# A change to a kernel

A Trainium2 kernel in Tile. Each change is traced through the code before it is run; then its result is given, and at the end why.

## The inputs

From the reference program:

~~~python
D_MODEL = 1024
BATCH = 1
SEQ = 256
DEPTH = 1
GRID_W = 64
CTX_LEN = 256
N_HEADS = 8
HEAD_DIM = 64
ATT_W = N_HEADS * HEAD_DIM
WIN_H = 8
WIN_W = 16
POOL_WINDOWS = (2, 4, 8, 16)
POOL_GROUPS = 4
POOL_DIM = 128
POOL_W = POOL_GROUPS * POOL_DIM
PROJ_W = 3 * ATT_W + POOL_W + 2 * D_MODEL
SPLIT_POINTS = (ATT_W, 2 * ATT_W, 3 * ATT_W, 3 * ATT_W + POOL_W, 3 * ATT_W + POOL_W + D_MODEL)
N_GROUPS = 4
EXPERTS_PER_GROUP = 8
N_EXPERTS = N_GROUPS * EXPERTS_PER_GROUP
TOP_K_EXPERT = 2
D_EXPERT = 512
N_MOD = 6
DEEPNORM_ALPHA = (2.0 * DEPTH) ** 0.25
DEEPNORM_BETA = (8.0 * DEPTH) ** -0.25
LN_EPS = 1e-5
NEG_INF = -1e30
kernel_name = "hybrid_natten_pool_hmoe_dit"
~~~

The reference program's inputs, by name, type and shape:

~~~text
x: float32 [1, 256, 1024]
c: float32 [1, 1024]
ctx: float32 [1, 256, 1024]
c_ctx: float32 [1024]
ln_in_g: float32 [1024]
ln_in_b: float32 [1024]
w_mod: float32 [1, 1024, 6144]
b_mod: float32 [1, 6144]
w_in: float32 [1, 1024, 4096]
rpb: float32 [1, 8, 15, 31]
w_pool_grp: float32 [1, 4, 128, 128]
pool_scale: float32 [1, 512]
w_attn_proj: float32 [1, 512, 1024]
w_pool_proj: float32 [1, 512, 1024]
w_out: float32 [1, 1024, 1024]
ln1_g: float32 [1, 1024]
ln1_b: float32 [1, 1024]
w_router_group: float32 [1, 1024, 4]
b_router_group: float32 [1, 4]
w_router_expert: float32 [1, 1024, 32]
b_router_expert: float32 [1, 32]
w_expert_gate: float32 [1, 32, 1024, 512]
w_expert_up: float32 [1, 32, 1024, 512]
w_expert_down: float32 [1, 32, 512, 1024]
ln2_g: float32 [1, 1024]
ln2_b: float32 [1, 1024]
~~~

## The kernel

This version passes the check below. Parts that the changes do not touch are left out, as marked.

~~~python
from contextlib import ExitStack
import concourse.bass as bass
import concourse.tile as tile
from concourse import mybir
from concourse.bass import ds
from concourse._compat import with_exitstack
F32 = mybir.dt.float32
F32R = mybir.dt.float32r
BF = mybir.dt.bfloat16
I32 = mybir.dt.int32
AF = mybir.ActivationFunctionType
OP = mybir.AluOpType
AX = mybir.AxisListType
PSUM = bass.MemoryType.PSUM
D = 1024
KD = 8
T = 256
H = 8
NE = 32
FE = 512
CAP = 64
OV = 25
EG = 2
ALPHA = 2.0 ** 0.25
EPS = 1e-5
NEG = -1e30
WINS = (2, 4, 8, 16)
PIECES = ((0, 256, 512, 768, 1024), (0, 256, 512, 768, 1024))
@with_exitstack
def block_kernel(ctx, tc, x, cx, cols, rows, gate_bias, bands, w_mod, w_in, bias, w_grp, w_attn, w_pool, w_out,
                 w_rg, w_re, b_r, w_gate, w_up, w_down, out):
    nc = tc.nc
    P = 128
    keep = ctx.enter_context(tc.tile_pool(name="keep", bufs=1))
    longs = ExitStack()
    N = longs.enter_context(tc.tile_pool(name="N", bufs=1))
    ring = ctx.enter_context(tc.tile_pool(name="ring", bufs=8, side="right"))
    ps = ctx.enter_context(tc.tile_pool(name="ps", bufs=1, space=PSUM))
    V = nc.vector
    def acc(name):
        return ps.tile([P, 512], F32, tag="acc", bufs=4, name=name)
    def two(name):
        return ps.tile([P, 512], F32, tag="two", bufs=2, name=name)
    def tmpb(name):
        return ps.tile([P, 512], F32, tag="tmp", bufs=2, name=name)
    def big(shape, name):
        return ring.tile(shape, F32, tag="big", name=name)
    early = [True]
    def fx(ins):
        return tc.keep_in_program_order(ins) if early[0] else ins
    def split(hi, lo, src, low=None):
        fx(nc.scalar.copy(hi, src))
        fx((low or V).tensor_sub(lo, src, hi.bitcast(F32)))
    def mm3(o, ws, i0, ms, j0, start, stop):
        for n, (a, b) in enumerate(((0, 0), (0, 1), (1, 0))):
            nc.tensor.matmul(o, lhsT=ws[a][i0], rhs=ms[b][j0], start=start and n == 0, stop=stop and n == 2,
                             skip_group_check=True)
    def flat(t):
        return t.rearrange("p a b -> p (a b)")
    ALL = slice(None)
    colt = keep.tile([P, 84], F32, name="colt")
    nc.sync.dma_start(colt, cols)
    G_IN, B_IN, B_SH, B_SC, C_LAT, C_CTX, L1G, L1B, B_SH2, B_SC2, P_SC = range(0, 88, 8)
    ident = keep.tile([P, P], F32, name="ident")
    nc.gpsimd.memset(ident, 1.0)
    nc.gpsimd.affine_select(ident, ident, pattern=[[1, P]], compare_op=OP.is_equal, fill=0.0, base=0,
                            channel_multiplier=-1)
    epst = keep.tile([P, 1], F32, name="epst")
    nc.gpsimd.memset(epst, EPS)
    selc = N.tile([P, 2], F32, name="selc")
    nc.gpsimd.tensor_add(selc, ident[:, 0:2], ident[:, 32:34])
    nc.gpsimd.tensor_add(selc, selc, ident[:, 64:66])
    nc.gpsimd.tensor_add(selc, selc, ident[:, 96:98])
    ones = N.tile([P, P], F32, name="ones")
    nc.gpsimd.memset(ones, 1.0)
    onesb = N.tile([P, P], BF, name="onesb")
    nc.gpsimd.memset(onesb, 1.0)
    before = N.tile([P, P], BF, name="before")
    nc.gpsimd.affine_select(before, onesb, pattern=[[1, P]], compare_op=OP.is_gt, fill=0.0, base=0,
                            channel_multiplier=-1)
    iota = keep.tile([P, CAP], F32, name="iota")
    nc.gpsimd.iota(iota, pattern=[[1, CAP]], base=1, channel_multiplier=0, allow_small_or_imprecise_dtypes=True)
    zeros = N.tile([P, 256], F32, name="zeros")
    nc.gpsimd.memset(zeros, 0.0)
    rev = N.tile([P, NE], F32, name="rev")
    nc.gpsimd.iota(rev, pattern=[[-1, NE]], base=NE, channel_multiplier=0, allow_small_or_imprecise_dtypes=True)
    hrow = [N.tile([P, D], F32, name=f"hrow{i}") for i in range(2)]
    g2b = keep.tile([P, D], F32, name="g2b")
    sil = N.tile([P, KD, 32], F32, name="sil")
    kv = keep.tile([P, 8, 512], F32, tag="k16", name="kv")
    kT, vr = kv[:, 0:4, :], kv[:, 4:8, :]
    xbs = ExitStack()
    XB = xbs.enter_context(tc.tile_pool(name="XB", bufs=2))
    wss = ExitStack()
    W = wss.enter_context(tc.tile_pool(name="W", bufs=4))
    xas = ExitStack()
    XA = xas.enter_context(tc.tile_pool(name="XA", bufs=2))
    gts = ExitStack()
    G = gts.enter_context(tc.tile_pool(name="G", bufs=1))
    atts = ExitStack()
    Q = atts.enter_context(tc.tile_pool(name="Q", bufs=1))
    S1 = atts.enter_context(tc.tile_pool(name="S1", bufs=2))
    ctxs = ExitStack()
    C = ctxs.enter_context(tc.tile_pool(name="C", bufs=2))
    def x4(X, name, dt=F32):
        return X.tile([P, D], dt, tag="x4", bufs=2, name=name)
    def moments(src, name):
        st = keep.tile([P, 2, 6], F32, tag="st", bufs=2, name=name + "st")
        for i in range(2):
            V.bn_stats(st[:, i, :], src[i])
        mv = keep.tile([P, 4], F32, tag="mv", bufs=4, name=name + "mv")
        V.bn_aggr(mv[:, 0:2], flat(st))
        nc.scalar.activation(mv[:, 2:3], mv[:, 1:2], AF.Sqrt, bias=epst, scale=1.0)
        V.reciprocal(mv[:, 3:4], mv[:, 2:3])
        return mv
    def halves(t):
        return [t[:, 512 * j:512 * j + 512] for j in range(2)]
    V.memset(sil, 0.0)
    for j, c0 in enumerate((C_LAT, C_CTX)):
        with tc.high_priority():
            nc.scalar.activation(sil[:, :, j], colt[:, c0:c0 + 8], AF.Silu)
    mu4 = N.tile([P, 4], F32, name="mu4")
    with tc.high_priority():
        nc.scalar.activation(mu4[:, 0:1], epst, AF.Sqrt)
    w_in_k = w_in.rearrange("(k p) f -> p k f", p=P)
    w_mod_k = w_mod.rearrange("(k p) f -> p k f", p=P)
    wqs, wms = {}, {}
    def load_mod(k):
        wms[k] = big([P, KD, 2, P], f"wm{k}")
        for s in range(2):
            nc.sync.dma_start(wms[k][:, :, s, :], w_mod_k[:, :, D * s + P * k:D * s + P * k + P])
    def load_qk(k):
        if k % 2 == 0:
            wqs[k] = wqs[k + 1] = big([P, 2, D], f"wq{k}")
        nc.sync.dma_start(wqs[k][:, k % 2, :], w_in_k[:, k, 0:D])
    xn = []
    def load_x(i):
        t = x4((XA, XB)[i // 2], f"xn{i}")
        nc.sync.dma_start(t, (x if i < 2 else cx)[P * (i % 2):P * (i % 2) + P, :])
        xn.append(t)
    load_mod(0)
    for i in range(4):
        load_x(i)
    load_qk(0)
    def spread(i):
        st = keep.tile([P, 2, 6], F32, tag="st", bufs=2, name=f"x{i}st")
        for j, t in enumerate(halves(xn[i])):
            fx(V.bn_stats(st[:, j, :], t))
        mv = keep.tile([P, 4], F32, tag="mv", bufs=4, name=f"x{i}mv")
        fx(V.bn_aggr(mv[:, 0:2], flat(st)))
        fx(nc.scalar.activation(mv[:, 2:3], mv[:, 1:2], AF.Sqrt, bias=epst, scale=1.0))
        return mv
    def normalise(i, mv):
        fx(V.reciprocal(mv[:, 3:4], mv[:, 2:3]))
        if i % 2:
            fx(V.tensor_scalar(xn[i], xn[i], mv[:, 0:1], mv[:, 3:4], op0=OP.subtract, op1=OP.mult))
        else:
            fx(V.scalar_tensor_tensor(mv[:, 2:3], mv[:, 0:1], -1.0, mv[:, 3:4], op0=OP.mult, op1=OP.mult))
            fx(nc.scalar.activation(xn[i], xn[i], AF.Identity, bias=mv[:, 2:3], scale=mv[:, 3:4]))
    def wsplit(src, name, low=None):
        hi = W.tile([P, 512], F32R, tag="whi", name=name + "h")
        lo = W.tile([P, 512], F32R, tag="wlo", name=name + "l")
        split(hi, lo, src, low)
        return hi, lo
    hL = G.tile([P, 2, KD, 256], F32R, name="hL")
    hC = C.tile([P, 2, KD, 256], F32R, bufs=1, name="hC")
# ... lines 167 to 169 left out
    bst = Q.tile([P, H, 6, 64], F32, name="bst")
    qT = Q.tile([P, 4, 256], F32, name="qT")
    def modulation(k):
# ... lines 173 to 181 left out
        pms = C.tile([P, 2, P], F32, tag="pms", name=f"pms{k}")
        fx(V.tensor_copy(flat(pms), pm[:, 0:256]))
        return pm, pms
    def modulation_columns(k, pm, pms):
        for s in range(2):
            tc.keep_in_program_order(nc.tensor.matmul(pm[:, 256 + 2 * s:258 + 2 * s], lhsT=pms[:, s, :], rhs=selc, start=True, stop=True))
        mc = C.tile([P, 2, 2], F32, tag="mc", name=f"mc{k}")
        fx(V.tensor_scalar(mc[:, 0], pm[:, 256:258], colt[:, B_SH + k:B_SH + k + 1], None, op0=OP.add))
        fx(V.tensor_scalar(mc[:, 1], pm[:, 258:260], colt[:, B_SC + k:B_SC + k + 1], 1.0, op0=OP.add, op1=OP.add))
        sc = C.tile([P, 2, 2], F32, tag="sc", name=f"sc{k}")
        fx(V.scalar_tensor_tensor(sc[:, 0], mc[:, 1], colt[:, B_IN + k:B_IN + k + 1], mc[:, 0], op0=OP.mult,
                               op1=OP.add))
        fx(V.tensor_scalar(sc[:, 1], mc[:, 1], colt[:, G_IN + k:G_IN + k + 1], None, op0=OP.mult))
        return sc
    def turn_x(k, js):
        pt = tmpb(f"pt{k}{js[0]}")
        for i in range(2 * js[0], 2 * js[-1] + 2):
            nc.tensor.transpose(pt[:, P * i:P * i + P], xn[i][:, P * k:P * k + P], ident)
        return pt
    def modulate(k, sc, js, pt=None):
        pt = pt or turn_x(k, js)
        hm = C.tile([P, 512], F32, tag="hm", name=f"hm{k}{js[0]}")
        for j in js:
            hs = slice(256 * j, 256 * j + 256)
            fx(V.tensor_scalar(hm[:, hs], pt[:, hs], sc[:, 1, j:j + 1], sc[:, 0, j:j + 1], op0=OP.mult, op1=OP.add))
            split(hTs[j][0][:, k, :], hTs[j][1][:, k, :], hm[:, hs])
    def queries(k):
        ws = first.pop(0) if first else wsplit(wqs[k][:, k % 2, 0:512], f"wqs{k}")
        for m in range(4):
            mm3(qa[m // 2][:, 256 * (m % 2):256 * (m % 2) + 256], ws, (ALL, slice(P * m, P * m + P)),
                hTs[0], (ALL, k), k == 0 and m % 2 == 0, k == 7)
    def keys(k):
        ws = first.pop(0) if first else wsplit(wqs[k][:, k % 2, 512:1024], f"wks{k}")
        for m in range(4):
            for j in range(2):
                mm3(ka[m][:, 256 * j:256 * j + 256], ws, (ALL, slice(P * m, P * m + P)), hTs[j], (ALL, k),
                    k == 0 and j == 0, k == 7)
# ... lines 219 to 254 left out
    gin, bin_ = (N.tile([P, D], F32, tag=f"bc{i}", name=f"gb{i}") for i in range(2))
# ... lines 256 to 260 left out
    G2c = keep.tile([P, KD], F32, name="G2c")
    B2c = keep.tile([P, KD], F32, name="B2c")
    shc = N.tile([P, KD], F32, name="shc")
    scc = N.tile([P, KD], F32, name="scc")
    gbias = N.tile([P, 2, 256], F32, name="gbias")
# ... lines 266 to 268 left out
    def mod_sum(n, E=V):
# ... lines 270 to 272 left out
        if ms is None:
            ms = N.tile([P, 256], F32, tag="ms", bufs=2, name=f"ms{n}")
# ... lines 275 to 301 left out
        def cc(base):
            return colt[:, base + 2 * (n % 4):base + 2 * (n % 4) + 2]
# ... lines 304 to 310 left out
    def scores(n):
# ... lines 312 to 315 left out
        sb = S1.tile([P, 512], F32, tag="sb", bufs=4, name=f"sb{n}")
        mx = S1.tile([P, 8], F32, tag="mx", bufs=6, name=f"mx{n}")
# ... lines 318 to 325 left out
    def turn_p(n):
        sb = sbs.pop(n)
        pt = tmpb(f"ptt{n}")
        for j in range(4):
            nc.tensor.transpose(pt[:, P * j:P * j + P], sb[:, P * j:P * j + P], ident)
        t = S.tile([P, 4, P], F32, tag="pT", bufs=4, name=f"pT{n}")
        nc.scalar.copy(flat(t), pt)
        pTs[n] = t
# ... lines 334 to 336 left out
    g1b = N.tile([P, D], F32, tag="bc0", name="g1b")
# ... lines 338 to 353 left out
    S = scrs.enter_context(tc.tile_pool(name="S", bufs=2))
# ... lines 355 to 378 left out
    B = gts.enter_context(tc.tile_pool(name="B", bufs=1))
    ring2 = ctx.enter_context(tc.tile_pool(name="ring2", bufs=4, side="right"))
    wpa = keep.tile([P, 4, D], F32, tag="k16", name="wpa")
    band = big([P, 4, 2, 256], "band")
    nc.sync.dma_start(band, bands)
    ur = B.tile([P, 2, 512], F32, name="ur")
# ... lines 385 to 397 left out
    wgt = B.tile([P, 4, P], F32, name="wgt")
    nc.sync.dma_start(wgt, w_grp.rearrange("g i o -> i g o"))
    ypT = [x4(XB, f"ypT{i}", F32R).rearrange("p (k t) -> p k t", k=4) for i in range(2)]
    for g in range(4):
# ... lines 402 to 405 left out
        pd = B.tile([P, 256], F32, tag="pd", bufs=2, name=f"pd{g}")
# ... lines 407 to 409 left out
        py = B.tile([P, 256], F32, tag="pd", bufs=2, name=f"py{g}")
        nc.scalar.activation(py, pq[:, 0:256], AF.Copy, scale=colt[:, P_SC + g:P_SC + g + 1])
        split(ypT[0][:, g, :], ypT[1][:, g, :], py)
    sg = [ring2.tile([P, KD, 256], F32, tag="big2", name=f"sg{b}") for b in range(2)]
# ... lines 414 to 430 left out
    ring3 = ctx.enter_context(tc.tile_pool(name="ring3", bufs=3, side="right"))
    for b, w in enumerate((w_attn, w_pool)):
# ... lines 433 to 447 left out
        if b == 0:
            xas.close()
            ring5 = ctx.enter_context(tc.tile_pool(name="ring5", bufs=1, side="right"))
        if b == 1:
            mT = keep.tile([P, 2, KD, 256], F32R, tag="k16", name="mT")
# ... lines 453 to 473 left out
    rw = N.tile([P, D], F32, tag="bc1", name="rw")
# ... lines 475 to 481 left out
    gb = N.tile([P, 72], F32, name="gb")
    for i, t in enumerate((GW, BW)):
        V.tensor_reduce(gb[:, 36 * i:36 * i + 36], t.rearrange("p k e -> p e k"), axis=AX.X, op=OP.add)
    brow = N.tile([1, 36], F32, name="brow")
# ... lines 486 to 489 left out
    gbs = N.tile([P, 72], F32, name="gbs")
# ... lines 491 to 495 left out
    rst = [N.tile([P, 2, 6], F32, name=f"rst{i}") for i in range(2)]
    def logits(j, i):
        for k in range(4):
            nc.tensor.matmul(pls[i][:, 0:36], lhsT=rT[j][:, k, P * i:P * i + P], rhs=GW[:, 4 * j + k, :],
                             start=j == 0 and k == 0, stop=j == 1 and k == 3)
    for j in range(2):
        cs = slice(512 * j, 512 * j + 512)
        oa = [acc(f"oa{i}{j}") for i in range(2)]
        todo = []
        for k in range(KD):
# ... lines 506 to 516 left out
            else:
                todo.append((k, ws))
        for i in range(2):
            ts = slice(P * i, P * i + P)
            for k, ws in todo:
                mm3(oa[i], mT2, (ALL, k, ts), ws, (ALL, ALL), False, k == 7)
            h = hrow[i][:, cs]
            V.scalar_tensor_tensor(h, h, ALPHA, oa[i], op0=OP.mult, op1=OP.add)
            V.bn_stats(rst[i][:, j, :], h)
            pt = tmpb(f"pth{i}{j}")
            hv = h.rearrange("p (a q b) -> p a b q", a=2, b=2)
            for k in range(4):
                nc.tensor.transpose(pt[:, P * k:P * k + P], hv[:, k // 2, k % 2, :], ident)
            nc.scalar.copy(rT[j][:, :, ts], pt.rearrange("p (a b) -> p a b", a=4))
        if j == 0:
            for i in range(2):
                logits(0, i)
    wss.close()
    ring4 = ctx.enter_context(tc.tile_pool(name="ring4", bufs=2, side="right"))
# ... lines 536 to 539 left out
    ring6 = ctx.enter_context(tc.tile_pool(name="ring6", bufs=1, side="right"))
    lg = N.tile([P, 2, 36], F32, name="lg")
    hx = keep.tile([P, 2, 2, KD, P], F32R, tag="k16", name="hx")
    for i in range(2):
        mv = N.tile([P, 5], F32, name=f"rmv{i}")
        V.bn_aggr(mv[:, 0:2], flat(rst[i]))
        nc.scalar.activation(mv[:, 2:3], mv[:, 1:2], AF.Sqrt, bias=epst, scale=1.0)
        V.reciprocal(mv[:, 3:4], mv[:, 2:3])
        V.tensor_scalar(mv[:, 4:5], mv[:, 3:4], -1.0, None, op0=OP.mult)
        mvs.append(mv)
    for i in range(2):
        V.scalar_tensor_tensor(lg[:, i, :], gbs[:, 0:36], mvs[i][:, 0:1], pls[i][:, 0:36], op0=OP.mult, op1=OP.subtract)
        V.scalar_tensor_tensor(lg[:, i, :], lg[:, i, :], mvs[i][:, 4:5], gbs[:, 36:72], op0=OP.mult, op1=OP.add)
    for i in range(2):
        hv = [hx[:, a, i].rearrange("p (a b) q -> p a b q", a=4) for a in range(2)]
        z = N.tile([P, D], F32, tag=f"bc{i}", name=f"z{i}")
# ... lines 556 to 558 left out
        zv = z.rearrange("p (a q b) -> p a b q", a=4, b=2)
        n = 4 if i == 0 else 2
        nc.gpsimd.tensor_sub(hv[1][:, 0:n], zv[:, 0:n], hv[0][:, 0:n].bitcast(F32))
        if n < 4:
            rest = (hv[1][:, n:4], zv[:, n:4], hv[0][:, n:4].bitcast(F32))
    def rt(shape, name):
        return N.tile(shape, F32, name=name)
    def kt(shape, name):
        return keep.tile(shape, F32, name=name)
    def bc(a, n):
        return a.unsqueeze(2).to_broadcast([P, 2, n])
    def ttr(o, a, b, op, m):
        V.tensor_tensor_reduce(o, a, b, 1.0, -3.0e38, op, OP.max, m)
    g2 = []
    for j in range(2):
        pb = acc(f"pg{j}")
        for n, ms in sums[2 * j:2 * j + 2]:
            tc.keep_in_program_order(nc.tensor.matmul(pb[:, 256 * (n % 2):256 * (n % 2) + 256], lhsT=ones, rhs=ms, start=True, stop=True))
        g2.append(pb)
    warm = two("warm")
    for _ in range(3):
        tc.keep_in_program_order(nc.tensor.matmul(warm[0:36], lhsT=lg[:, 1, :], rhs=hrow[1][:, 0:512], start=True, stop=True))
    gm = rt([P, 2], "gm")
    V.tensor_reduce(gm, lg[:, :, 0:4], axis=AX.X, op=OP.max)
    g4 = rt([P, 2, 4], "g4")
    gx = rt([P, 2], "gx")
# ... lines 585 to 589 left out
    se = [rt([P, 2, NE], f"se{j}") for j in range(2)]
    mm = rt([P, 2, 2], "mm")
    for i in range(2):
        ttr(se[0][:, i].rearrange("p (g e) -> p g e", g=4), lg[:, i, 4:36].rearrange("p (g e) -> p g e", g=4),
            g4[:, i, :].unsqueeze(2).to_broadcast([P, 4, 8]), OP.add, mm[:, i, 0:1])
    eq = [rt([P, 2, NE], f"eq{j}") for j in range(2)]
    oh = [kt([P, 2, NE], f"oh{j}") for j in range(2)]
    ox = rt([P, 2, 2], "ox")
    asg = N.tile([P, 2, NE], BF, name="asg")
    for j in range(2):
        V.tensor_tensor(eq[j], se[j], bc(mm[:, :, j], NE), op=OP.is_equal)
        for i in range(2):
            ttr(eq[j][:, i], eq[j][:, i], rev, OP.mult, ox[:, i, j:j + 1])
        for i in range(2):
            if j == 0:
                V.tensor_scalar(oh[0][:, i], eq[0][:, i], ox[:, i, 0:1], -3.0e38, op0=OP.is_equal, op1=OP.mult)
            else:
                V.scalar_tensor_tensor(asg[:, i], eq[1][:, i], ox[:, i, 1:2], oh[0][:, i], op0=OP.is_equal,
                                       op1=OP.add)
        if j == 0:
            for i in range(2):
                ttr(se[1][:, i], se[0][:, i], oh[0][:, i], OP.add, mm[:, i, 1:2])
            for i in range(2):
                V.tensor_scalar(oh[0][:, i], eq[0][:, i], ox[:, i, 0:1], None, op0=OP.is_equal)
    for i in range(2):
        V.tensor_scalar(oh[1][:, i], eq[1][:, i], ox[:, i, 1:2], None, op0=OP.is_equal)
    E = nc.gpsimd
# ... lines 617 to 622 left out
    ee = kt([P, 2], "ee")
    E.tensor_sub(ee, mm[:, :, 1], mm[:, :, 0])
    nc.scalar.activation(ee, ee, AF.Exp)
    for j in range(2):
        nc.scalar.copy(g2b[:, 512 * j:512 * j + 512], g2[j])
    dn = kt([P, 2], "dn")
    E.tensor_mul(dn, ee, gs[:, :, 0])
# ... lines 630 to 633 left out
    comb = keep.tile([P, 2, NE], F32, name="comb")
    E.tensor_mul(comb, oh[0], bc(pw[:, :, 0], NE))
    E.tensor_mul(oh[1], oh[1], bc(pw[:, :, 1], NE))
    E.tensor_add(comb, comb, oh[1])
    pos = keep.tile([P, 2, NE], F32, name="pos")
    for i in range(2):
        pl = tmpb(f"pc_{i}")
        if i == 1:
            nc.tensor.matmul(pl[:, 0:NE], lhsT=onesb, rhs=asg[:, 0, :], start=True, stop=False)
        nc.tensor.matmul(pl[:, 0:NE], lhsT=before, rhs=asg[:, i, :], start=i == 0, stop=True)
        V.scalar_tensor_tensor(pos[:, i, :], pl[:, 0:NE], 1.0, asg[:, i, :], op0=OP.add, op1=OP.mult)
    pl = tmpb("pcnt")
    for i in range(2):
        nc.tensor.matmul(pl[:, 0:NE], lhsT=onesb, rhs=asg[:, i, :], start=i == 0, stop=i == 1)
    cnt = keep.tile([P, 1], I32, name="cnt")
    V.tensor_reduce(cnt, pl[:, 0:NE], axis=AX.X, op=OP.max)
    longs.close()
    M = ctx.enter_context(tc.tile_pool(name="M", bufs=2))
    ring7 = ctx.enter_context(tc.tile_pool(name="ring7", bufs=1, side="right"))
    pinned = [False]
    def pin(ins):
        return tc.keep_in_program_order(ins) if pinned[0] else ins
    def mm(*a, **k):
        return pin(nc.tensor.matmul(*a, **k))
    def tr(*a):
        return pin(nc.tensor.transpose(*a))
    def dispatch(n, posv, combv, io, tag):
        w = n * CAP
        OH = keep.tile([P, 2, EG * CAP], F32R, tag="OH", name="OH" + tag)[:, :, 0:w]
        OG = M.tile([P, 2, w], F32, tag="OG", name="OG" + tag)
        for i in range(2):
            o = OH[:, i, :].rearrange("p (e s) -> p e s", e=n)
            V.tensor_tensor(o, io.unsqueeze(1).to_broadcast([P, n, CAP]),
                            posv[:, i, :].unsqueeze(2).to_broadcast([P, n, CAP]), op=OP.is_equal)
        if tag == "d0":
            tc.keep_in_program_order(V.tensor_sub(*rest))
        xg = M.tile([P, KD, w], F32, tag="xg", name="xg" + tag)
        def step(k2):
            pd = tmpb("pd" + tag + str(k2))
            for kk in range(2):
                k = 2 * k2 + kk
                for a in range(4):
                    mm(pd[:, w * kk:w * kk + w], lhsT=hx[:, a % 2, a // 2, k, :],
                                     rhs=OH[:, a // 2, :], start=a == 0, stop=a == 3)
            for kk in range(2):
                k = 2 * k2 + kk
                src = pd[:, w * kk:w * kk + w]
                if kk:
                    nc.scalar.activation(xg[:, k, :], src, AF.Identity, bias=B2c[:, k:k + 1], scale=G2c[:, k:k + 1])
                else:
                    V.tensor_scalar(xg[:, k, :], src, G2c[:, k:k + 1], B2c[:, k:k + 1], op0=OP.mult, op1=OP.add)
            for i in range(2 if k2 == 3 else 0):
                o = OH[:, i, :].rearrange("p (e s) -> p e s", e=n)
                ins = V.tensor_tensor(OG[:, i, :].rearrange("p (e s) -> p e s", e=n), o.bitcast(F32),
                                      combv[:, i, :].unsqueeze(2).to_broadcast([P, n, CAP]), op=OP.mult)
                if tag == "d0":
                    tc.keep_in_program_order(ins)
        return xg, OG, step
    def gate_up(xg, c0, wgu, tag, mid=None):
        gu = two("gu" + tag).rearrange("p (a b) -> p a b", a=2)
        for k in range(KD):
            if mid:
                mid(k)
            w = wgu(k)
            for f in range(2):
                mm(gu[64 * f:64 * f + 64], lhsT=xg[:, k, c0:c0 + CAP],
                                 rhs=w[:, :, 256 * f:256 * f + 256], start=k == 0, stop=k == 7)
        si = M.tile([P, 256], F32, tag="si", bufs=1, name="si" + tag)
        nc.scalar.activation(si, gu[:, 0, :], AF.Silu)
        V.tensor_mul(si, gu[:, 1, :], si)
        return si
    def turn(si, tag):
        pt = tmpb("pat" + tag)
        for m in range(2):
            tr(pt[:, P * m:P * m + P], si[:, P * m:P * m + P], ident)
        aT = M.tile([P, 2, 2, CAP], F32, tag="aT", bufs=2, name="aT" + tag)
        nc.scalar.copy(aT.rearrange("p a b c -> p (a b c)"), pt[:, 0:256])
        return aT
    def down(aT, wd, ypt, par, tag):
        y = tmpb("y" + tag)
        for f in range(4):
            w = wd(f)
            for d in range(2):
                mm(y[64 * d:64 * d + 64], lhsT=aT[:, f % 2, f // 2, :],
                                 rhs=w[:, 512 * d:512 * d + 512], start=f == 0, stop=f == 3)
        yp = ypt()
        for d in range(2):
            V.tensor_mul(yp[64 * par:64 * par + 64, 512 * d:512 * d + 512], y[64 * d:64 * d + 64],
                         g2b[64 * d:64 * d + 64, 512 * d:512 * d + 512])
        return yp
    def spread_back(OG, c0, n, tag):
        po = tmpb("pot" + tag)
        for i in range(2):
            tr(po[0:n, P * i:P * i + P], OG[:, i, c0:c0 + n], ident)
        OT = M.tile([P, 256], F32, tag="OT", bufs=1, name="OT" + tag)
        V.tensor_copy(OT[0:n], po[0:n, 0:256])
        return OT
    r1, r2, r3, r4 = (ring, "big"), (ring2, "big2"), (ring3, "big3"), (ring4, "big4")
    order = [r2] * 2 + [r3] * 3 + [r1] * 4 + [r2] * 2 + [r1] * 4 + [r4] * 2 + [(ring6, "big6"), (ring7, "big7")]
    order.insert(5, (ring5, "big5"))
    slot = [0]
    def wtile(shape, name):
        r, t = order[slot[0] % 20]
        slot[0] += 1
        return r.tile(shape, F32, tag=t, name=name)
    def load_gate_up(e):
        ts = []
        for q in range(4):
            t = wtile([P, 2, 2, 512], f"wgu{e}_{q}")
            for s, w in enumerate((w_gate, w_up)):
                nc.sync.dma_start(t[:, s], w[e].rearrange("(a p b) f -> a p b f", a=4, b=2)[q])
            ts.append(t)
        return lambda k: ts[k // 2][:, :, k % 2, :]
    def load_down(e):
        ts = []
        for q in range(2):
            t = wtile([P, 2, D], f"wd{e}_{q}")
            wk = w_down[e].rearrange("(k p) f -> p k f", p=P)
            nc.sync.dma_start(t, wk[:, 2 * q:2 * q + 2, :])
            ts.append(t)
        return lambda f: ts[f // 2][:, f % 2, :]
    ya = [[acc(f"ya{i}{d}") for d in range(2)] for i in range(2)]
    def group(e0, n):
        es = slice(e0, e0 + n)
        return dispatch(n, pos[:, :, es], comb[:, :, es], iota, f"d{e0}")
    def overflow():
        with tc.For_i(0, NE, 1) as ev:
            pe = M.tile([P, 2, 2], F32, tag="pe", bufs=1, name="pe")
            V.tensor_copy(pe[:, 0, :].unsqueeze(2), pos[:, :, ds(ev, 1)])
            V.tensor_copy(pe[:, 1, :].unsqueeze(2), comb[:, :, ds(ev, 1)])
            def wgu(k):
                t = M.tile([P, 2, 512], F32, tag="yp", bufs=1, name=f"owg{k}")
                for s, w in enumerate((w_gate, w_up)):
                    nc.gpsimd.dma_start(t[:, s:s + 1, :],
                                      w[ds(ev, 1)].rearrange("o (a p b) f -> p (o a) b f", a=4, b=2)[:, k // 2, k % 2:k % 2 + 1, :])
                return t
            def wd(f):
                t = M.tile([P, 1, D], F32, tag="yp", bufs=1, name=f"owd{f}")
                nc.gpsimd.dma_start(t, w_down[ds(ev, 1)].rearrange("o (k p) f -> p (o k) f", p=P)[:, f:f + 1, :])
                return t[:, 0, :]
            for b in range(1, T // CAP):
                io = M.tile([P, CAP], F32, tag="io", bufs=1, name=f"io{b}")
                V.tensor_scalar(io, iota, float(CAP * b), None, op0=OP.add)
                xg, OG, step = dispatch(1, pe[:, 0, :].unsqueeze(2), pe[:, 1, :].unsqueeze(2), io, f"o{b}")
                si = gate_up(xg, 0, wgu, f"o{b}", lambda k: k % 2 or step(k // 2))
                yp = down(turn(si, f"o{b}"), wd, lambda: M.tile([P, D], F32, tag="yp", bufs=1, name=f"ypo{b}"), 0, f"o{b}")
                OT = spread_back(OG, 0, CAP, f"o{b}")
                for i in range(2):
                    for d in range(2):
                        cs = slice(512 * d, 512 * d + 512)
                        po = tmpb(f"po{b}{i}{d}")
                        mm(po, lhsT=OT[0:CAP, P * i:P * i + P], rhs=yp[0:CAP, cs], start=True,
                                         stop=True)
                        V.tensor_add(res[:, i, cs], res[:, i, cs], po)
    def two_rows(i, name):
        r, t = wtile([P, 2, D], name + "r"), wtile([P, 2, D], name)
        nc.sync.dma_start(r[0:1], rows[:, D * i:D * i + 2 * D])
        for j in range(2):
            for d in range(2):
                c = slice(512 * d, 512 * d + 512)
                nc.gpsimd.partition_broadcast(t[:, j, c], r[0:1, j, c])
        return t
    def first_residual():
        r = wtile([P, 2, D], "res")
        l1 = two_rows(2, "l1")
        for i in range(2):
            o = r[:, i]
            a, b = (hx[:, j, i].rearrange("p (a b) q -> p a b q", a=4).bitcast(F32) for j in range(2))
            V.tensor_add(o.rearrange("p (a q b) -> p a b q", a=4, b=2), a, b)
            V.scalar_tensor_tensor(o, o, ALPHA, l1[:, 0], op0=OP.mult, op1=OP.mult)
            V.scalar_tensor_tensor(o, l1[:, 1], ALPHA, o, op0=OP.mult, op1=OP.add)
        return r
    parts = sorted(((i, a, b) for i in range(2) for a, b in zip(PIECES[i], PIECES[i][1:])),
                   key=lambda t: (t[1] // 256 + t[0] * 1.5, t[1]))
    loaded, groups, acts, outs = {}, {}, {}, {}
    def last_two(e):
        for i in range(2):
            loaded[e + i] = (load_gate_up(e + i), {})
        for i, a, b in parts:
            wds = loaded[e + i][1]
            if a % 512 == 0:
                wds[a // 512] = wtile([P, 4, 512], f"wd{e + i}_{a // 512}")
            nc.sync.dma_start(wds[a // 512][:, :, a % 512:a % 512 + b - a],
                              w_down[e + i].rearrange("(k p) f -> p k f", p=P)[:, :, a:b])
    def load_ahead(e):
        if e < NE - 2:
            loaded[e] = (load_gate_up(e), load_down(e))
        elif e == NE - 2:
            last_two(e)
    def start_pair(e):
        if e % 2 == 0:
            OG = groups[e // 2][1]
            outs[e // 2] = (spread_back(OG, 0, 2 * CAP, f"e{e}"), M.tile([P, D], F32, tag="yp", bufs=1, name=f"yp{e}"))
    def finish(e):
        down(acts[e], loaded[e][1], lambda: outs[e // 2][1], e % 2, f"e{e}")
    def gather_pair(e, ids=((0, 0), (0, 1), (1, 0), (1, 1))):
        OT, yp = outs[e // 2]
        for i, d in ids:
            mm(ya[i][d], lhsT=OT[:, P * i:P * i + P], rhs=yp[:, 512 * d:512 * d + 512], start=e < 2,
               stop=e >= NE - 2)
    load_ahead(0)
    load_ahead(1)
    groups[0] = group(0, EG)
    acts_in = {}
    PIN = 28
    def prepare(g):
        if g not in groups and 2 * g < NE:
            groups[g] = group(EG * g, EG)
            return list(range(4))
        return []
    def old_work(e):
        acts[e] = turn(acts_in.pop(e), f"e{e}")
        start_pair(e)
        finish(e)
        if e % 2:
            gather_pair(e)
    for e in range(NE):
        if e == OV - 1:
            res = first_residual()
        load_ahead(e + 2)
        if e == NE - 4:
            l2 = two_rows(4, "l2")
        last = e >= NE - 2
        pinned[0] = e < 2 or e >= PIN
        todo = prepare(e // 2 + 1) if e % 2 and e >= PIN else []
        g = e // 2
        def mid(k):
            if e == 0 and k % 2 == 0:
                for k2 in ((0, 1), (2,), (3,), ())[k // 2]:
                    groups[0][2](k2)
            if e < PIN or e == PIN:
                if e - 1 in acts_in and k == (2 if e == 1 else 1):
                    acts[e - 1] = turn(acts_in.pop(e - 1), f"e{e - 1}")
                    mine.append(e - 1)
                if mine and k == (3 if e == 1 else 2):
                    start_pair(e - 1)
                    finish(e - 1)
                    if e % 2 == 0:
                        gather_pair(e - 1)
                    mine.clear()
            if todo and k in (2, 4):
                groups[g + 1][2](todo.pop(0))
            if e == NE - 1 and k == 2:
                acts[e - 1] = turn(acts_in.pop(e - 1), f"e{e - 1}")
                start_pair(e - 1)
        mine = []
        if e % 2 == 0 and e:
            for k2 in prepare(g):
                groups[g][2](k2)
        si = gate_up(groups[g][0], CAP * (e % 2), loaded[e][0], f"e{e}", mid)
        acts_in[e] = si
        if e < PIN:
            if e == OV:
                old_work(e)
            if e % 2 == 1 and e != OV and e + 1 < NE:
                for k2 in prepare(g + 1):
                    groups[g + 1][2](k2)
        elif e == NE - 2:
            if PIN < e:
                gather_pair(e - 1)
        elif e == NE - 1:
            acts_in[e] = si
        else:
            late = e % 2 == 0 and e != PIN and e != OV + 1
            if late:
                gather_pair(e - 1, ((0, 0), (0, 1), (1, 0)))
            if todo:
                groups[g + 1][2](todo.pop(0))
            acts[e] = turn(acts_in.pop(e), f"e{e}")
            start_pair(e)
            if late:
                gather_pair(e - 1, ((1, 1),))
            if todo:
                groups[g + 1][2](todo.pop(0))
            finish(e)
            if e == OV:
                gather_pair(e)
        if e == OV:
            most = nc.values_load(cnt[0:1, 0:1], min_val=0, max_val=T)
            with tc.If(most > CAP):
                was, pinned[0] = pinned[0], False
                overflow()
                pinned[0] = was
        if e == OV + 1:
            for i in range(2):
                for d in range(2):
                    mm(ya[i][d], lhsT=ident, rhs=res[:, i, 512 * d:512 * d + 512], start=False,
                                     stop=False)
    OT, yp = outs[NE // 2 - 1]
    fx = tc.keep_in_program_order
    stats = [M.tile([P, 2, 6], F32, name=f"fst{i}", bufs=1) for i in range(2)]
    def piece(n, e, c, w):
        y = (two, tmpb)[n // 2 % 2](f"yl{n}")
        wd = loaded[NE - 2 + e][1][c // 512]
        for f in range(4):
            for d in range(2):
                o = c % 512 + w * d
                mm(y[64 * d:64 * d + 64, 0:w], lhsT=acts[NE - 2 + e][:, f % 2, f // 2, :], rhs=wd[:, f, o:o + w],
                   start=f == 0, stop=f == 3)
        for d in range(2):
            o = slice(c + w * d, c + w * d + w)
            fx(V.tensor_mul(yp[64 * e:64 * e + 64, o], y[64 * d:64 * d + 64, 0:w], g2b[64 * d:64 * d + 64, o]))
    def gather(c0, c1):
        for i in range(2):
            t = ya[i][c0 // 512]
            mm(t[:, c0 % 512:c0 % 512 + c1 - c0], lhsT=OT[:, P * i:P * i + P], rhs=yp[:, c0:c1], start=False,
               stop=c1 % 512 == 0)
            if c1 % 512 == 0:
                fx(V.bn_stats(stats[i][:, c0 // 512, :], t))
    ready = []
    for n, (i, a, b) in enumerate(parts):
        piece(n, i, a, (b - a) // 2)
        if n == 0:
            acts[NE - 1] = turn(acts_in.pop(NE - 1), f"e{NE - 1}")
        while ready:
            gather(*ready.pop(0))
        if i:
            ready.append((a, b))
    gather(*ready.pop(0))
    l2g, l2b = l2[:, 0], l2[:, 1]
    fin = keep.tile([P, 2, D], F32, tag="k16", name="fin")
    mvs = []
    for i in range(2):
        mv = M.tile([P, 5], F32, name=f"fmv{i}", bufs=1)
        fx(V.bn_aggr(mv[:, 0:2], flat(stats[i])))
        nc.scalar.activation(mv[:, 2:3], mv[:, 1:2], AF.Sqrt, bias=epst, scale=1.0)
        mvs.append(mv)
    def first(i, d):
        cs = slice(512 * d, 512 * d + 512)
        fx(V.scalar_tensor_tensor(fin[:, i, cs], ya[i][d], mvs[i][:, 0:1], l2g[:, cs], op0=OP.subtract, op1=OP.mult))
    def second(i, d):
        cs = slice(512 * d, 512 * d + 512)
        f = fin[:, i, cs]
        if i == 0:
            fx(nc.scalar.activation(f, f, AF.Copy, scale=mvs[i][:, 3:4]))
            fx(nc.gpsimd.tensor_add(f, f, l2b[:, cs]))
        else:
            fx(V.scalar_tensor_tensor(f, f, mvs[i][:, 3:4], l2b[:, cs], op0=OP.mult, op1=OP.add))
    def write(i, d):
        cs = slice(512 * d, 512 * d + 512)
        fx(nc.sync.dma_start(out[P * i:P * i + P, cs], fin[:, i, cs]))
    for i in range(2):
        for d in range(2):
            first(i, d)
            if d == 0:
                fx(V.reciprocal(mvs[i][:, 3:4], mvs[i][:, 2:3]))
            if i == 0:
                second(i, d)
# ... lines 982 to 986 left out
def kernel(**inputs):
# ... lines 988 to 991 left out
    def col(v):
        return np.asarray(v).reshape(-1, 128).T
    def pair(v):
        return np.asarray(v).reshape(4, 128, 2).transpose(1, 0, 2).reshape(128, 8)
# ... lines 996 to 999 left out
    arrays["cols"] = np.concatenate(
        [col(a["ln_in_g"]), col(a["ln_in_b"]), col(b_mod[0:1024]), col(b_mod[1024:2048]), col(a["c"][0]),
         col(a["c_ctx"]), pair(a["ln1_g"][0]), pair(a["ln1_b"][0]), pair(b_mod[3072:4096]), pair(b_mod[4096:5120]),
         col(a["pool_scale"][0])], axis=1)
    arrays["rows"] = np.concatenate(
        [a["ln_in_g"], a["ln_in_b"], a["ln1_g"][0], a["ln1_b"][0], a["ln2_g"][0], a["ln2_b"][0]])[None]
    arrays["gate_bias"] = np.stack([b_mod[2048:3072].reshape(4, 256), b_mod[5120:6144].reshape(4, 256)], axis=1)
    s, t = np.arange(256)[:, None], np.arange(256)[None, :]
    bands = []
    for w in WINS:
        lo, hi = np.maximum(t - w // 2, 0), np.minimum(t + w // 2, 256)
        bands.append(((s >= lo) & (s < hi)) / np.float32(hi - lo) - (s == t))
    arrays["bands"] = np.stack(bands).astype(np.float32).reshape(4, 2, 128, 256).transpose(2, 0, 1, 3)
    arrays["w_mod"] = a["w_mod"][0]
# ... lines 1014 to 1023 left out
    for n in ("w_expert_gate", "w_expert_up", "w_expert_down"):
        arrays[n] = a[n][0]
    nc = bacc.Bacc("TRN2", target_bir_lowering=False, num_devices=1)
    feed, args = {}, []
    for n, v in arrays.items():
        v = np.ascontiguousarray(v)
        feed[f"in_{n}_dram"] = v
        args.append(nc.dram_tensor(f"in_{n}_dram", v.shape, mybir.dt.from_np(v.dtype), kind="ExternalInput").ap())
    args.append(nc.dram_tensor("out_0_dram", (T, D), F32, kind="ExternalOutput").ap())
    with tile.TileContext(nc) as tc:
        block_kernel(tc, *args)
    r = run(nc, [feed], core_ids=[0])
    return r.results[0]["out_0_dram"].reshape(1, T, D)
~~~

## The check

Each version is built for the chip and then run in the instruction-level simulator with its race detector on. The run must end, and the outputs must be finite and agree with the reference within bounds. A version can fail by a data race, a semaphore race, a deadlock, NaN or inf, wrong values, a read of memory that it has not written, or a refusal by the build. The simulator fills memory that was never written with NaN and refuses most reads of bytes that still belong to an earlier tile. Tile gives a tile its slot at its first write; tiles of one tag take their slots in the order in which the code first writes them, while other ready work may be reordered; a deadlock over slots is found when the kernel is built. The race detector takes semaphore waits and drains, with what follows from them, as order. Queue order serves between TensorE's matmuls and transposes, except in the row-tile case below; on another engine it does not order a compute instruction's write after an earlier compute instruction's read, whatever the distance. It also counts as data races, when nothing orders them, two engines on one PSUM bank and 32-partition quadrant, reads included; two matmuls from different row tiles of one tiling mode into one bank and quadrant; and two Pool instructions in which different Q7 cores both read or both write the same 16 partitions, the cores being counted from each operand's start partition. A wait on an engine's compute instruction covers its earlier compute instructions. Most reads of SBUF or PSUM bytes last written under another tensor's name are refused, padding included.

## Change 1, to the kernel above

~~~diff
--- before.py
+++ after.py
@@ -18,9 +18,9 @@
 H = 8
 NE = 32
 FE = 512
-CAP = 64
-OV = 25
-EG = 2
+CAP = 32
+EG = 4
+OV = 23
 ALPHA = 2.0 ** 0.25
 EPS = 1e-5
 NEG = -1e30
@@ -645,8 +645,9 @@
     pl = tmpb("pcnt")
     for i in range(2):
         nc.tensor.matmul(pl[:, 0:NE], lhsT=onesb, rhs=asg[:, i, :], start=i == 0, stop=i == 1)
-    cnt = keep.tile([P, 1], I32, name="cnt")
-    V.tensor_reduce(cnt, pl[:, 0:NE], axis=AX.X, op=OP.max)
+    cnt = keep.tile([P, NE + 1], I32, name="cnt")
+    V.tensor_reduce(cnt[:, NE:NE + 1], pl[:, 0:NE], axis=AX.X, op=OP.max)
+    V.tensor_copy(cnt[:, 0:NE], pl[:, 0:NE])
     longs.close()
     M = ctx.enter_context(tc.tile_pool(name="M", bufs=2))
     ring7 = ctx.enter_context(tc.tile_pool(name="ring7", bufs=1, side="right"))
@@ -690,36 +691,35 @@
                     tc.keep_in_program_order(ins)
         return xg, OG, step
     def gate_up(xg, c0, wgu, tag, mid=None):
-        gu = two("gu" + tag).rearrange("p (a b) -> p a b", a=2)
+        gu = two("gu" + tag)[:, 0:256].rearrange("p (a b) -> p a b", a=2)
         for k in range(KD):
             if mid:
                 mid(k)
             w = wgu(k)
-            for f in range(2):
-                mm(gu[64 * f:64 * f + 64], lhsT=xg[:, k, c0:c0 + CAP],
-                                 rhs=w[:, :, 256 * f:256 * f + 256], start=k == 0, stop=k == 7)
-        si = M.tile([P, 256], F32, tag="si", bufs=1, name="si" + tag)
+            for f in range(4):
+                mm(gu[32 * f:32 * f + 32], lhsT=xg[:, k, c0:c0 + CAP],
+                   rhs=w[:, :, P * f:P * f + P], start=k == 0, stop=k == 7)
+        si = M.tile([P, P], F32, tag="si", bufs=2, name="si" + tag)
         nc.scalar.activation(si, gu[:, 0, :], AF.Silu)
         V.tensor_mul(si, gu[:, 1, :], si)
         return si
     def turn(si, tag):
         pt = tmpb("pat" + tag)
-        for m in range(2):
-            tr(pt[:, P * m:P * m + P], si[:, P * m:P * m + P], ident)
-        aT = M.tile([P, 2, 2, CAP], F32, tag="aT", bufs=2, name="aT" + tag)
-        nc.scalar.copy(aT.rearrange("p a b c -> p (a b c)"), pt[:, 0:256])
+        tr(pt[:, 0:P], si, ident)
+        aT = M.tile([P, 4, CAP], F32, tag="aT", bufs=2, name="aT" + tag)
+        nc.scalar.copy(flat(aT), pt[:, 0:P])
         return aT
     def down(aT, wd, ypt, par, tag):
         y = tmpb("y" + tag)
         for f in range(4):
             w = wd(f)
-            for d in range(2):
-                mm(y[64 * d:64 * d + 64], lhsT=aT[:, f % 2, f // 2, :],
-                                 rhs=w[:, 512 * d:512 * d + 512], start=f == 0, stop=f == 3)
+            for d in range(4):
+                mm(y[32 * d:32 * d + 32, 0:256], lhsT=aT[:, f, :], rhs=w[:, 256 * d:256 * d + 256],
+                   start=f == 0, stop=f == 3)
         yp = ypt()
-        for d in range(2):
-            V.tensor_mul(yp[64 * par:64 * par + 64, 512 * d:512 * d + 512], y[64 * d:64 * d + 64],
-                         g2b[64 * d:64 * d + 64, 512 * d:512 * d + 512])
+        for d in range(4):
+            V.tensor_mul(yp[32 * par:32 * par + 32, 256 * d:256 * d + 256], y[32 * d:32 * d + 32, 0:256],
+                         g2b[32 * d:32 * d + 32, 256 * d:256 * d + 256])
         return yp
     def spread_back(OG, c0, n, tag):
         po = tmpb("pot" + tag)
@@ -758,9 +758,7 @@
         return dispatch(n, pos[:, :, es], comb[:, :, es], iota, f"d{e0}")
     def overflow():
         with tc.For_i(0, NE, 1) as ev:
-            pe = M.tile([P, 2, 2], F32, tag="pe", bufs=1, name="pe")
-            V.tensor_copy(pe[:, 0, :].unsqueeze(2), pos[:, :, ds(ev, 1)])
-            V.tensor_copy(pe[:, 1, :].unsqueeze(2), comb[:, :, ds(ev, 1)])
+            mine = nc.values_load(cnt[0:1, ds(ev, 1)], min_val=0, max_val=T)
             def wgu(k):
                 t = M.tile([P, 2, 512], F32, tag="yp", bufs=1, name=f"owg{k}")
                 for s, w in enumerate((w_gate, w_up)):
@@ -771,7 +769,7 @@
                 t = M.tile([P, 1, D], F32, tag="yp", bufs=1, name=f"owd{f}")
                 nc.gpsimd.dma_start(t, w_down[ds(ev, 1)].rearrange("o (k p) f -> p (o k) f", p=P)[:, f:f + 1, :])
                 return t[:, 0, :]
-            for b in range(1, T // CAP):
+            def block(b):
                 io = M.tile([P, CAP], F32, tag="io", bufs=1, name=f"io{b}")
                 V.tensor_scalar(io, iota, float(CAP * b), None, op0=OP.add)
                 xg, OG, step = dispatch(1, pe[:, 0, :].unsqueeze(2), pe[:, 1, :].unsqueeze(2), io, f"o{b}")
@@ -785,6 +783,14 @@
                         mm(po, lhsT=OT[0:CAP, P * i:P * i + P], rhs=yp[0:CAP, cs], start=True,
                                          stop=True)
                         V.tensor_add(res[:, i, cs], res[:, i, cs], po)
+            with tc.If(mine > CAP):
+                pe = M.tile([P, 2, 2], F32, tag="pe", bufs=1, name="pe")
+                V.tensor_copy(pe[:, 0, :].unsqueeze(2), pos[:, :, ds(ev, 1)])
+                V.tensor_copy(pe[:, 1, :].unsqueeze(2), comb[:, :, ds(ev, 1)])
+                block(1)
+                for b in range(2, T // CAP):
+                    with tc.If(mine > CAP * b):
+                        block(b)
     def two_rows(i, name):
         r, t = wtile([P, 2, D], name + "r"), wtile([P, 2, D], name)
         nc.sync.dma_start(r[0:1], rows[:, D * i:D * i + 2 * D])
@@ -820,33 +826,31 @@
             loaded[e] = (load_gate_up(e), load_down(e))
         elif e == NE - 2:
             last_two(e)
-    def start_pair(e):
-        if e % 2 == 0:
-            OG = groups[e // 2][1]
-            outs[e // 2] = (spread_back(OG, 0, 2 * CAP, f"e{e}"), M.tile([P, D], F32, tag="yp", bufs=1, name=f"yp{e}"))
-    def finish(e):
-        down(acts[e], loaded[e][1], lambda: outs[e // 2][1], e % 2, f"e{e}")
-    def gather_pair(e, ids=((0, 0), (0, 1), (1, 0), (1, 1))):
-        OT, yp = outs[e // 2]
-        for i, d in ids:
-            mm(ya[i][d], lhsT=OT[:, P * i:P * i + P], rhs=yp[:, 512 * d:512 * d + 512], start=e < 2,
-               stop=e >= NE - 2)
+    def open_group(g):
+        outs[g] = (spread_back(groups[g][1], 0, P, f"g{g}"), M.tile([P, D], F32, tag="yp", bufs=1, name=f"yp{g}"))
+    def close_group(g):
+        OT, yp = outs[g]
+        for i in range(2):
+            for d in range(2):
+                mm(ya[i][d], lhsT=OT[:, P * i:P * i + P], rhs=yp[:, 512 * d:512 * d + 512], start=g == 0, stop=False)
+    def prepare(g):
+        groups[g] = group(EG * g, EG)
+        return groups[g][2]
     load_ahead(0)
     load_ahead(1)
-    groups[0] = group(0, EG)
+    step = prepare(0)
     acts_in = {}
-    PIN = 28
-    def prepare(g):
-        if g not in groups and 2 * g < NE:
-            groups[g] = group(EG * g, EG)
-            return list(range(4))
-        return []
     def old_work(e):
         acts[e] = turn(acts_in.pop(e), f"e{e}")
-        start_pair(e)
-        finish(e)
-        if e % 2:
-            gather_pair(e)
+        if e % EG == 0:
+            open_group(e // EG)
+        down(acts[e], loaded[e][1], lambda: outs[e // EG][1], e % EG, f"e{e}")
+        if e % EG == EG - 1:
+            close_group(e // EG)
+    def dispatch_next(g):
+        step = prepare(g)
+        for k2 in range(4):
+            step(k2)
     for e in range(NE):
         if e == OV - 1:
             res = first_residual()
@@ -854,85 +858,46 @@
         if e == NE - 4:
             l2 = two_rows(4, "l2")
         last = e >= NE - 2
-        pinned[0] = e < 2 or e >= PIN
-        todo = prepare(e // 2 + 1) if e % 2 and e >= PIN else []
-        g = e // 2
+        pinned[0] = e < 1 or last
+        g, j = e // EG, e % EG
         def mid(k):
             if e == 0 and k % 2 == 0:
-                for k2 in ((0, 1), (2,), (3,), ())[k // 2]:
-                    groups[0][2](k2)
-            if e < PIN or e == PIN:
-                if e - 1 in acts_in and k == (2 if e == 1 else 1):
-                    acts[e - 1] = turn(acts_in.pop(e - 1), f"e{e - 1}")
-                    mine.append(e - 1)
-                if mine and k == (3 if e == 1 else 2):
-                    start_pair(e - 1)
-                    finish(e - 1)
-                    if e % 2 == 0:
-                        gather_pair(e - 1)
-                    mine.clear()
-            if todo and k in (2, 4):
-                groups[g + 1][2](todo.pop(0))
+                step(k // 2)
+            if e - 1 in acts_in and e - 1 < NE - 2 and k == 2:
+                old_work(e - 1)
             if e == NE - 1 and k == 2:
                 acts[e - 1] = turn(acts_in.pop(e - 1), f"e{e - 1}")
-                start_pair(e - 1)
-        mine = []
-        if e % 2 == 0 and e:
-            for k2 in prepare(g):
-                groups[g][2](k2)
-        si = gate_up(groups[g][0], CAP * (e % 2), loaded[e][0], f"e{e}", mid)
-        acts_in[e] = si
-        if e < PIN:
-            if e == OV:
-                old_work(e)
-            if e % 2 == 1 and e != OV and e + 1 < NE:
-                for k2 in prepare(g + 1):
-                    groups[g + 1][2](k2)
-        elif e == NE - 2:
-            if PIN < e:
-                gather_pair(e - 1)
-        elif e == NE - 1:
-            acts_in[e] = si
-        else:
-            late = e % 2 == 0 and e != PIN and e != OV + 1
-            if late:
-                gather_pair(e - 1, ((0, 0), (0, 1), (1, 0)))
-            if todo:
-                groups[g + 1][2](todo.pop(0))
-            acts[e] = turn(acts_in.pop(e), f"e{e}")
-            start_pair(e)
-            if late:
-                gather_pair(e - 1, ((1, 1),))
-            if todo:
-                groups[g + 1][2](todo.pop(0))
-            finish(e)
-            if e == OV:
-                gather_pair(e)
+        acts_in[e] = gate_up(groups[g][0], CAP * j, loaded[e][0], f"e{e}", mid)
+        if j == EG - 2 and e < NE - EG and e != OV - 1:
+            dispatch_next(g + 1)
         if e == OV:
-            most = nc.values_load(cnt[0:1, 0:1], min_val=0, max_val=T)
+            old_work(e)
+            most = nc.values_load(cnt[0:1, NE:NE + 1], min_val=0, max_val=T)
             with tc.If(most > CAP):
                 was, pinned[0] = pinned[0], False
                 overflow()
                 pinned[0] = was
+            dispatch_next(g + 1)
         if e == OV + 1:
             for i in range(2):
                 for d in range(2):
                     mm(ya[i][d], lhsT=ident, rhs=res[:, i, 512 * d:512 * d + 512], start=False,
                                      stop=False)
-    OT, yp = outs[NE // 2 - 1]
+    OT, yp = outs[NE // EG - 1]
     fx = tc.keep_in_program_order
     stats = [M.tile([P, 2, 6], F32, name=f"fst{i}", bufs=1) for i in range(2)]
     def piece(n, e, c, w):
         y = (two, tmpb)[n // 2 % 2](f"yl{n}")
         wd = loaded[NE - 2 + e][1][c // 512]
         for f in range(4):
-            for d in range(2):
+            for d in range(4):
                 o = c % 512 + w * d
-                mm(y[64 * d:64 * d + 64, 0:w], lhsT=acts[NE - 2 + e][:, f % 2, f // 2, :], rhs=wd[:, f, o:o + w],
+                mm(y[32 * d:32 * d + 32, 0:w], lhsT=acts[NE - 2 + e][:, f, :], rhs=wd[:, f, o:o + w],
                    start=f == 0, stop=f == 3)
-        for d in range(2):
+        p = 64 + 32 * e
+        for d in range(4):
             o = slice(c + w * d, c + w * d + w)
-            fx(V.tensor_mul(yp[64 * e:64 * e + 64, o], y[64 * d:64 * d + 64, 0:w], g2b[64 * d:64 * d + 64, o]))
+            fx(V.tensor_mul(yp[p:p + 32, o], y[32 * d:32 * d + 32, 0:w], g2b[32 * d:32 * d + 32, o]))
     def gather(c0, c1):
         for i in range(2):
             t = ya[i][c0 // 512]
@@ -942,7 +907,7 @@
                 fx(V.bn_stats(stats[i][:, c0 // 512, :], t))
     ready = []
     for n, (i, a, b) in enumerate(parts):
-        piece(n, i, a, (b - a) // 2)
+        piece(n, i, a, (b - a) // 4)
         if n == 0:
             acts[NE - 1] = turn(acts_in.pop(NE - 1), f"e{NE - 1}")
         while ready:
~~~

### Trace

1. The hunks in order.
- Constants: `CAP` 32, `EG` 4, `OV` 23. `EG * CAP` stays 128.
- `cnt` becomes [P, 33] int32, with a maximum in column 32 and counts in 0:32.
- `gate_up`, `turn`, `down`: four column tiles of 32 partitions in one bank; tags `si` (bufs 2), `aT`, `two`, `tmp`.
- `overflow`: a register load per expert, `block(b)`, nested `tc.If`.
- `open_group`/`close_group`/`prepare`/`old_work`/`dispatch_next` replace the pair functions; tags `yp`, `OT`, `xg`, `OG`, `OH`.
- Main loop: pinning only for e = 0, 30, 31; overflow at e = 23.
- Tail: `piece` with four column tiles, w = 64, rows 64 + 32e of `yp`.

2. `cnt`. `V.tensor_reduce(cnt[:, NE:NE + 1], pl...)` writes column 32; `V.tensor_copy(cnt[:, 0:NE], pl[:, 0:NE])` writes 0 to 31. Both read one PSUM tensor and write SBUF int32. Counts are integers up to 256, so the conversion is exact. The load at `OV` reads column 32 and the loop reads `ds(ev, 1)` with ev 0 to 31. All those bytes are written under this name before `longs.close()`.

3. Space. `cnt` grows by 128 bytes per partition in `keep`, and `iota` shrinks from 256 to 128. In `M`, `si` is 1 x 1024 before and 2 x 512 now. `aT` falls from 2 x 1024 to 2 x 512. `OG`, `xg`, `OH` have w = 128 as before. Nothing grows overall.

4. `gate_up`. Is the layout right? `two(...)[:, 0:256]` viewed as [P, 2, 128]; for f = 0..3 the output is partitions 32f..32f+31, 256 columns. `lhsT=xg[:, k, c0:c0 + CAP]` is K = 128, M = 32, and `rhs=w[:, :, P * f:P * f + P]` is [128, 2, 128]. The output starts at 0, 32, 64, 96, which the Trainium skill's TensorE page gives as legal column tiles. Each f has its own `start` at k = 0. Does that clear another f's sum? The PSUM page measures the cleared zone as the bank times the quadrants written, so each f clears only its own quadrant. All four matmuls take all rows, hence share no bank from different row tiles.

5. `turn` and `down`. `si[32f + c, q]` holds activation 128f + q of slot c. The transpose gives `pt[q, 32f + c]`, and `aT[:, f, :]` is [128, 32] for inner rows 128f + q. `load_down` returns `ts[f // 2][:, f % 2, :]`, block k = f of `(k p)`, so the rows match. The last experts use `wd[:, f, o:o + w]` from the same `(k p)` view. In `down`, y quadrant d holds columns 256d..256d+255, and the multiply reads `g2b` at the same partitions and columns, both legal starts. There is one SBUF input, so no quadrant mismatch. `g2b` rows come from a matmul whose `lhsT` is `ones`, thus every partition holds the same values.

6. Groups. For g = 0: e = 0 runs steps 0..3 at k = 0, 2, 4, 6. Step k2 writes `xg` columns 2k2 and 2k2 + 1, just before they are read. At e = 1, k = 2, `old_work(0)` opens group 0; at e = 4, k = 2, `old_work(3)` closes it with start=True. At e = 5 group 1 opens. `yp` and `OT` with bufs=1 are therefore released before their next first write. `yp` is written at partitions 32 par for par 0..3 and all four column blocks: full. `OT` row 32j + s matches `yp` row 32j + s.

7. Does every group get dispatched exactly once? j = 2 with e < 28 and e != 22: e = 2, 6, 10, 14, 18 give groups 1 to 5, and 26 gives 7. At e = 23 the closing `dispatch_next(g + 1)` gives 6. Group 0 comes from `step = prepare(0)`. `xg` and `OG` have two slots, with g and g+1 live; group g-1 closed at e = 4g. This holds.

8. Name capture: `mid` reads `step` of the kernel's scope, but `block` and `dispatch_next` bind their own local `step`. `mine` is local in `overflow`; its old use in `mid` is gone. No `PIN`, `start_pair` or `finish` is left in the printed lines.

9. Weight slots with the earlier `OV`. At e = 22, experts 0..23 took 144 slots, so `res` is slot 144 (index 4, `ring3`), and l1 takes 145 and 146. Their predecessors are 124, 125 (expert 20's down) and 126 (expert 21's gate), all finished in code order. Expert 24 takes 147..152, 25 takes 153..158, 26 takes 159..164, and 164 reuses `res`'s slot. That load is written at e = 24 before the `ident` matmuls on `res`. A deadlock? Those matmuls need `res` and `ya`, while expert 26's down weights are needed only at e = 27; the DMA simply waits. The loads placed before the `If` (to 158) reuse up to 138, expert 23's first gate tile, read before the `If`. No cycle there.

10. The end of the ring: experts 24..29 finish at 182; `last_two` takes 183..194, l2 takes 195 and 196, reusing 175 and 176, expert 28's down weights. Those are now read at e = 29. Nothing before the tail needs l2, and only output stores follow on that queue. No cycle.

11. Overflow. At e = 23, `old_work(22)` ran in `mid`, then `old_work(23)` closes group 5 before the `If`, so `yp`, `OT` and `OH` are free. In e = 24, `e - 1 in acts_in` is false because 23 was popped. Block b covers ranks 32b + 1 to 32b + 32 by `io`; block 1 runs if the count exceeds 32, block b in 2..7 if it exceeds 32b. Skipped blocks hold no rank. `pe` is written before block 1, in the same branch. `OT[0:CAP]` and `yp[0:CAP]` are written 32 rows deep by `spread_back` with n = 32 and `down` with par 0. The residual matmuls with K = 32 all start at row 0, so one row tile.

12. Is `nc.values_load(cnt[0:1, ds(ev, 1)])` legal in a loop, with three nested conditions? Its result stays in use through the inner `If`s. The Trainium skill does not say how a sequencer load takes a register offset. The language offers `ds` slices and `If`; this stays an open risk, small but real.

13. Tail. `old_work(29)` runs at e = 30; `turn(30)` at e = 31, k = 2; `turn(31)` after piece 0. `si` has two slots, `aT` too, holding 30 and 31. `OT, yp = outs[7]`, opened by `old_work(28)`. Pairs 28, 29 wrote rows 0..63 through `down`; pieces write p = 64 and 96. Each piece spans 256 columns as four of 64. Parts run (0,0), (0,256), (1,0), (0,512), (1,256) and so on; a range is gathered one piece after expert 31's part, when all 128 rows exist. `close_group(7)` never runs, and `gather` adds that group once. The counts agree.

14. Pinning less at e = 1 and 28, 29 frees order only; dependencies and the code order of slots stay. In `tmp` (bufs=2), each of `pat`, `pot`, `y`, `pd` is evacuated without needing a later `tmp` tile.

15. Weighing. No printed line gives a conflict, a wrong index or an unwritten read. The riskiest new access is the loop's `cnt[0:1, ds(ev, 1)]`; its data are closed by `V.tensor_copy(cnt[:, 0:NE], pl[:, 0:NE])`, and its form remains the main doubt, as a build refusal. The forecast is a pass. Parts of `kernel`, `modulation`, `mod_sum` and `scores` are left out, but the change does not touch them.

Verdict before the run: it passes the check (chance of passing: 77 in 100).

### Result

The version passed the check. It also gave the right result on a Trainium2 chip.

## Why change 1 passed

A near version deadlocked:

~~~text
DeadlockException: Deadlock detected!
Tile xgo1_5341 (needed by I-5304, BassTileConditionalBlock from kernel.py::874) is waiting for a slot of tag 'xg' of pool 'M' (bufs=2); only 1 of that tag's slots is held (by xgd24_5137), but this control-flow block can't start until as many are free as its body uses.
Tile wd26_1_6503 (needed by I-6504, InstDMACopy from kernel.py::752) is waiting for a slot of tag 'big3' of pool 'ring3' (bufs=3); all of that tag's slots are held by res_5042, wd26_0_6501, wgu26_3_6498.
[cut]
~~~

From that version to this one:

~~~diff
--- before.py
+++ after.py
@@ -848,4 +848,8 @@
         if e % EG == EG - 1:
             close_group(e // EG)
+    def dispatch_next(g):
+        step = prepare(g)
+        for k2 in range(4):
+            step(k2)
     for e in range(NE):
         if e == OV - 1:
@@ -865,8 +869,6 @@
                 acts[e - 1] = turn(acts_in.pop(e - 1), f"e{e - 1}")
         acts_in[e] = gate_up(groups[g][0], CAP * j, loaded[e][0], f"e{e}", mid)
-        if j == EG - 2 and e < NE - EG:
-            step = prepare(g + 1)
-            for k2 in range(4):
-                step(k2)
+        if j == EG - 2 and e < NE - EG and e != OV - 1:
+            dispatch_next(g + 1)
         if e == OV:
             old_work(e)
@@ -876,4 +878,5 @@
                 overflow()
                 pinned[0] = was
+            dispatch_next(g + 1)
         if e == OV + 1:
             for i in range(2):
~~~

The easiest place to break was the tag `xg` (bufs=2) around the overflow `tc.If` at e = 23. By the message, a control-flow block starts only when as many slots are free as its body uses. One was held, so the body's `xg` tiles evidently need both.

In the near version, `prepare(g + 1)` ran at e = 22 as well, so `xgd24` held a slot before the block. Group 6 gives it up only after `gate_up` of e = 27. The block's body and `gate_up` of e = 24 to 27 both first write tiles of tag `two`, which take their slots in the order of the code, so those calls come only after the block; and `wd26_1` waits in `ring3`, where `res`, `wd26_0` and `wgu26_3` hold all three slots. `res` is freed by the `ident` matmuls at e = 24, which need the block's additions to `res`. The message names the two waits; the links between them are read from the code, and its cut part may hold more.

`e != OV - 1` skips the early dispatch, and `dispatch_next(g + 1)` after the `If` creates group 6 once the block is written. At the block only group 5's `xg` is outstanding, and its last reader, `gate_up` of e = 23, stands before it. `wd26_1` still waits for `res`, but the block no longer waits for `xgd24`, whose readers come only after the block.

The trace in hindsight. The forecast was right. Step 7 recorded the deciding fact, group 6 dispatched at e = 23 instead of e = 22, but only as a count of groups. Step 9 found `wd26_1` (slot 164) waiting for `res` (slot 144), yet tested the loop without the block's own slot needs. Step 11 freed `yp`, `OT` and `OH` and never asked about `xg`, so the real risk was left open. The result settles step 12's doubt whether the build accepts `cnt[0:1, ds(ev, 1)]` and the nested `If`s. Whether the chip's inputs entered the overflow branch is not shown.

To carry over. When a prefetch stands near a conditional block, count the free slots of every tag the block's body uses at its entry, and follow each holder's release, through data and through the code order of each tag's slots, to anything that can come only after the block.
